# A change to a kernel

A Trainium2 kernel in Tile. Each change is traced through the code before it is run; then its result is given, and at the end why.

## The inputs

From the reference program:

~~~python
D_MODEL = 2048
BATCH = 1
SEQ = 512
DEPTH = 1
DEC_BATCH = 8
DEC_SEQ = 8
PAST_LEN = 512
PAGE_SIZE = 128
RET_HEADS = 4
RET_DK = 256
RET_DV = 256
RET_WIDTH = RET_HEADS * RET_DV
RET_CHUNK = 128
NSA_HEADS = 16
NSA_KV = 4
NSA_REP = NSA_HEADS // NSA_KV
HEAD_DIM = 64
NSA_WIDTH = NSA_HEADS * HEAD_DIM
CMP_LEN = 32
CMP_STRIDE = 16
CMP_HIDDEN = 256
SEL_BLK = 64
SEL_TOPK = 16
WINDOW = 512
WIN_QBLK = 128
SEL_QBLK = 32
SCALE = HEAD_DIM ** -0.5
D_MIX = RET_WIDTH + NSA_WIDTH
SPLITS = (RET_HEADS * RET_DK, RET_HEADS * RET_DK, RET_WIDTH, RET_WIDTH, NSA_WIDTH, 6 * NSA_KV * HEAD_DIM, 3 * NSA_HEADS)
D_IN = sum(SPLITS)
D_FF = 5632
CONV_W = 3
EPS = 1e-6
kernel_name = 'retnet_nsa_hymba_convffn_step'
_drawn_inputs = setup_inputs
def setup_inputs(seed: int = 0) -> dict:
    key = jax.random.key(seed)
    ks = iter(jax.random.split(key, 32))
    def nrm(shape, scale):
        return jax.random.normal(next(ks), shape, jnp.float32) * scale
    n_pages = PAST_LEN // PAGE_SIZE
    n_used = DEC_BATCH * n_pages
    n_pool = n_used + max(1, n_used // 4)
    win_buf = min(WINDOW, PAST_LEN)
    L = DEPTH
    return {
        'x_prompt': nrm((BATCH, SEQ, D_MODEL), 1.0),
        'x_sample': nrm((DEC_BATCH, DEC_SEQ, D_MODEL), 1.0),
        'cache_kv': nrm((L, n_pool, PAGE_SIZE, 4, NSA_KV, HEAD_DIM), 1.0),
        'cache_win': nrm((L, DEC_BATCH, win_buf, 2, NSA_KV, HEAD_DIM), 1.0),
        'state_ret': nrm((L, DEC_BATCH, RET_HEADS, RET_DK, RET_DV), 0.5),
        'state_conv': nrm((L, DEC_BATCH, CONV_W - 1, 2 * D_FF), 1.0),
        'page_table': jax.random.permutation(next(ks), n_pool)[:n_used].reshape(DEC_BATCH, n_pages).astype(jnp.int32),
        'g_attn': 1.0 + nrm((L, D_MODEL), 0.1),
        'w_in': nrm((L, D_MODEL, D_IN), D_MODEL ** -0.5),
        'q_norm': 1.0 + nrm((L, HEAD_DIM), 0.1),
        'k_norm_cmp': 1.0 + nrm((L, HEAD_DIM), 0.1),
        'k_norm_slc': 1.0 + nrm((L, HEAD_DIM), 0.1),
        'k_norm_win': 1.0 + nrm((L, HEAD_DIM), 0.1),
        'cmp_pe': nrm((L, 2, CMP_LEN, HEAD_DIM), 0.5),
        'cmp_w1': nrm((L, 2, CMP_LEN, HEAD_DIM, CMP_HIDDEN), (CMP_LEN * HEAD_DIM) ** -0.5),
        'cmp_b1': nrm((L, 2, CMP_HIDDEN), 0.01),
        'cmp_w2': nrm((L, 2, CMP_HIDDEN, HEAD_DIM), CMP_HIDDEN ** -0.5),
        'cmp_b2': nrm((L, 2, HEAD_DIM), 0.01),
        'ret_gn': 1.0 + nrm((L, RET_HEADS, RET_DV), 0.1),
        'w_out': nrm((L, D_MIX, D_MODEL), D_MIX ** -0.5),
        'g_ffn': 1.0 + nrm((L, D_MODEL), 0.1),
        'w_up': nrm((L, D_MODEL, 2 * D_FF), D_MODEL ** -0.5),
        'conv_w': nrm((L, CONV_W, 2 * D_FF), CONV_W ** -0.5),
        'conv_b': nrm((L, 2 * D_FF), 0.01),
        'w_down': nrm((L, D_FF, D_MODEL), D_FF ** -0.5),
    }
def setup_inputs(seed=0):
    import zlib
    import numpy as np
    out = dict(_drawn_inputs(seed))
    spreads = {}
    factors = {'q_norm': 3.494, 'k_norm_cmp': 8.0, 'cmp_b1': 8.0, 'cmp_b2': 8.0, 'conv_b': 8.0}
    for name, (base, spread) in spreads.items():
        noise = np.random.default_rng([zlib.crc32(name.encode()), seed]).standard_normal(out[name].shape)
        drawn = base * np.exp(spread * noise) if base else spread * noise
        out[name] = __import__('jax').numpy.asarray(drawn.astype(out[name].dtype))
    for name, factor in factors.items():
        out[name] = (out[name] * factor).astype(out[name].dtype)
    return out
~~~

## The kernel

This version passes the check below. Parts that the changes do not touch are left out, as marked.

~~~python
from collections import deque
from contextlib import ExitStack
import numpy as np
import concourse.bass as bass
from concourse import mybir
from concourse.bass import ds
F32 = mybir.dt.float32
F32R = mybir.dt.float32r
I32 = mybir.dt.int32
AF = mybir.ActivationFunctionType
ALU = mybir.AluOpType
AX = mybir.AxisListType
PSUM = bass.MemoryType.PSUM
DRAM = bass.MemoryType.DRAM
NT = 576
NP = 512
HB = 288
# ... lines 18 to 22 left out
PSB = {"fa": 4, "zp": 2}
# ... lines 24 to 26 left out
class Stream:
# ... lines 28 to 41 left out
    def add(self, key, ap, shape, sub):
        if key not in self.raws:
            self.raws[key] = (ap, shape)
            self.raw_order.append(key)
        self.chunks.append((key, sub))
        self.last_use[key] = len(self.chunks) - 1
        return len(self.chunks) - 1
# ... lines 49 to 51 left out
        t = self.k.wpool.tile([128] + list(shape), F32, name="raw", tag="raw", bufs=self.raw_bufs)
# ... lines 53 to 67 left out
        src = sub(self.raw_tiles[key])
# ... lines 69 to 90 left out
    def get(self, j):
        if j >= self.prepped:
            self.prep_to(j + 1)
        if j >= self.split:
            self._lo()
        return self.parts.pop(j)
# ... lines 97 to 101 left out
class Clock:
    def __init__(self):
        self.at = {"pe": 0.0, "dve": 0.0, "act": 0.0, "pool": 0.0, "sync": 0.0}
# ... lines 105 to 107 left out
    def issue(self, eng, outs, ins, cost, dma=0.0):
# ... lines 109 to 111 left out
        for x in ins:
            t = max(t, self.written.get(x, -1e9) + 180)
        for x in outs:
            t = max(t, self.read.get(x, -1e9) + 180)
        self.at[eng] = t + cost
# ... lines 117 to 119 left out
        for x in ins:
            self.read[x] = max(self.read.get(x, 0.0), end)
# ... lines 122 to 136 left out
    def ready(self, *tiles):
        return max([self.written.get(t.tensor.name, 0.0) for t in tiles], default=0.0)
# ... lines 139 to 186 left out
class ActCost:
    def __init__(self):
        self.table = None
    def __call__(self, f, a, kw):
        fn = a[2] if len(a) > 2 else kw.get("func")
        c = 1.0 * _n(a[0]) + (110 if kw.get("accum_out") is not None else 10)
# ... lines 193 to 205 left out
class Pool:
    def __init__(self, pool, clock, bufs):
        self.pool, self.clock, self.bufs, self.rings = pool, clock, bufs, {}
    def tile(self, shape, dtype, name, tag=None, bufs=None):
        kw = {} if bufs is None else {"bufs": bufs}
        t = self.pool.tile(shape, dtype, name=name, **({} if tag is None else {"tag": tag}), **kw)
        ring = self.rings.setdefault(tag or name, deque())
        ring.append(t.tensor.name)
        if len(ring) > (bufs or self.bufs):
            old, c = ring.popleft(), self.clock
            c.read[t.tensor.name] = max(c.read.get(old, 0.0), c.written.get(old, 0.0))
        return t
class Thread:
    def __init__(self, gen, time, last):
        self.gen, self.time, self.last, self.eng, self.done = gen, time, last, "pe", False
class Kern:
    def __init__(self, tc, a):
# ... lines 223 to 227 left out
        self.slots = {}
        self.held = set()
    def pool(self, es, name, bufs=1, **kw):
# ... lines 231 to 239 left out
        while not all(t.done for t in ths):
            yield WAIT
    def step(self, th):
        k = self.clock
        while True:
# ... lines 245 to 269 left out
            elif isinstance(d, tuple):
# ... lines 271 to 315 left out
    def split_ps(self, hi, lo, src, p):
        self.held.add(p.tensor.name)
        return self.spawn(self._split(hi, lo, src, p), first=True)
    def split_sb(self, hi, lo, src):
        return self.spawn(self._split(hi, lo, src), first=True)
    def _split(self, hi, lo, src, p=None):
# ... lines 322 to 338 left out
    def ps(self, tag):
        if tag == "zp":
            t = self.psum.tile([128, 1024], F32, name=tag, tag=tag, bufs=PSB[tag])
            self.slots.setdefault(tag, deque(maxlen=PSB[tag])).append(t.tensor.name)
            return t
        i = min(range(PSB[tag]), key=lambda i: self.bank_free(tag, i))
        t = self.psum.tile([128, 512], F32, name=tag, tag=f"{tag}{i}", bufs=1)
        self.slots[tag, i] = t.tensor.name
        return t
    def bank_free(self, tag, i):
        s = self.slots.get((tag, i))
        if s is None:
            return i - 10.0
        if s in self.held:
            return 1e18
        return max(self.clock.read.get(s, 0.0), self.clock.written.get(s, 0.0))
    def slot_free(self, tag):
        if tag == "fa":
            return min(self.bank_free(tag, i) for i in range(PSB[tag]))
        s = self.slots.get(tag, ())
        if len(s) < PSB[tag]:
            return 0.0
        return max(self.clock.read.get(s[0], 0.0), self.clock.written.get(s[0], 0.0))
    def want(self, tag, hold=False):
# ... lines 363 to 366 left out
        if hold:
            self.held.add(t.tensor.name)
        return t
    def done(self, t):
        self.held.discard(t.tensor.name)
    def zp(self):
        free = self.slot_free("zp")
        t = self.ps("zp")
        self.clock.read[t.tensor.name] = free
        return t
    @staticmethod
    def halves(ps):
        return ps.rearrange("p (a b) -> p a b", a=2)[:, :, :HB]
# ... lines 380 to 384 left out
    def gemm(self, tiles, on_kt=None, before=None, ahead=None):
        outs = [self.zp() for _ in tiles]
        nq = len(tiles[0][0])
        for q in range(nq):
            parts = [self.st.get(t[0][q]) for t in tiles]
            for i in range(4):
                if before:
                    before(tiles[0][2][4 * q + i])
                for t, o, (hi, lo) in zip(tiles, outs, parts):
# ... lines 394 to 402 left out
                    for n, (w, x, m) in enumerate(passes):
                        for h in range(2):
                            self.mm(o[:m, 512 * h:512 * h + HB], w[:, i, :m], x[:, HB * h:HB * h + HB],
# ... lines 406 to 460 left out
        p = self.ps("fa")
# ... lines 462 to 464 left out
        p = self.ps("fa")
# ... lines 466 to 492 left out
    def x_tile(self, kt):
# ... lines 494 to 496 left out
        p = self.ps("fa")
        for t in range(4):
            self.tr(p[:, 128 * t:128 * t + 128], x[:, t, 128 * i:128 * i + 128])
        if i == 0:
            if self.px:
                self.done(self.px)
            self.px = self.ps("fa")
            self.held.add(self.px.tensor.name)
# ... lines 505 to 522 left out
        src, o = (x[:, t], self.ss[:, t, b:b + 1]) if t < 4 else (d, self.ssd[:, b:b + 1])
# ... lines 524 to 536 left out
    def x_rstd(self, r):
        p = self.ps("fa")
        for t in range(4):
            self.tr(p[:, 128 * t:128 * t + 128], r[:, t:t + 1].to_broadcast([128, 128]))
        self.act(self.rstd[:, :NP], p)
        pd = self.ps("fa")
        self.tr(pd[:, :64], r[:64, 4:5].to_broadcast([64, 128]))
        self.act(self.rstd[:, NP:], pd[:, :64])
# ... lines 545 to 549 left out
    def ev(self, ps, M=128, scale=None):
        z = self.z()
        r = self.h2(self.rstd[:M])
# ... lines 553 to 558 left out
    def gates_done(self, ps):
# ... lines 560 to 564 left out
        tt(z[:48], z[:48], self.rstd[:48], ALU.mult)
# ... lines 566 to 633 left out
    def kv_done(self, kind, gp, ps):
# ... lines 635 to 643 left out
        elif kind in ("k_cmp", "v_cmp"):
# ... lines 645 to 892 left out
    def att_group(self, pool, st, g, dc, blk):
# ... lines 894 to 896 left out
        def load(kind, n):
# ... lines 898 to 901 left out
            elif kind == "q":
# ... lines 903 to 914 left out
        for i, (kind, n) in enumerate(items):
# ... lines 916 to 926 left out
            elif kind == "q":
# ... lines 928 to 1053 left out
    def att_values(self, pool, st, g, r, half, spans, P, m, ths):
# ... lines 1055 to 1118 left out
        if all(st.get((("mix", g, i), "n")) == 4 for i in range(2)):
# ... lines 1120 to 1232 left out
        add = lambda c0, c1, col: self.nc.vector.tensor_tensor_reduce(
            out=P[:, pc + c0:pc + c1], in0=p[:, c0:c1], in1=bias[:, pc + c0:pc + c1], scale=1.0,
            scalar=-3e38, op0=ALU.add, op1=ALU.max, accum_out=m[:, col:col + 1])
# ... lines 1236 to 1442 left out
        of = pool.tile([128, 2, NP], F32, name="of", tag="of")
# ... lines 1444 to 1621 left out
    def xload(self, ot, pool, tags):
        if ot < 16:
            x = pool.tile([128, NT], F32, name="xr", tag=tags[ot % 2])
            self.nc.sync.dma_start(out=x, in_=self.xT[ot])
            return x
    def part_done(self, ot, ps, x):
        h = self.z("hx")
        self.nc.vector.tensor_tensor(self.h2(h), self.halves(ps), self.h2(x), ALU.add)
        self.nc.gpsimd.dma_start(out=self.xT[ot], in_=h)
    def out_done(self, ot, ps, x):
        nc = self.nc
        i = ot % 8
        h = x
        nc.vector.tensor_tensor(self.h2(h), self.halves(ps), self.h2(x), ALU.add)
        nc.gpsimd.dma_start(out=self.xT[ot], in_=h)
        X = self.z("X")
        nc.vector.scalar_tensor_tensor(X, h, self.vec[:, 16 + ot:17 + ot], self.rstd, op0=ALU.mult, op1=ALU.mult)
# ... lines 1639 to 1644 left out
        first, second = X[:, :HB], X[:, HB:]
        parts = {}
        if ot < 8:
            t = self.z("T12")
            self.sub(t[:, :HB], second, first)
            parts = {"B11": first, "T1": t[:, :HB]}
            self.halfway = X, t
        else:
            X0, t = self.halfway
            u = self.z("T34")
            self.sub(t[:, HB:], second, t[:, :HB])
            self.sub(u[:, HB:], first, t[:, HB:])
            self.sub(u[:, :HB], second, X0[:, HB:])
            parts = {"B21": first, "T4": u[:, HB:], "T2": t[:, HB:], "B22": second, "T3": u[:, :HB]}
            if ot == 15:
                parts = {n: parts[n] for n in ("T4", "B21", "T2", "T3", "B22")}
                square()
        for n, src in parts.items():
            self.act(self.B[n][0][i // 4][:, i % 4], src)
        def rest():
# ... lines 1665 to 1667 left out
            if ot < 15:
                square()
        self.rest = rest
    def second_norm(self):
        def use(i, r):
            c, r = (slice(NP, NT), r[:, 64:128]) if i else (slice(0, NP), r)
            self.nc.vector.tensor_copy(self.rstd[:, c], r)
        yield from self.norms([self.ssq], NT, self.ones, 2048, use, self.xroot)
    def ffn_consts(self):
        nc, a = self.nc, self.a
        pool = self.fpool
        self.cw = pool.tile([128, 4, 88], F32, name="cw", tag="cw")
        for j in range(4):
# ... lines 1681 to 1686 left out
            nc.vector.tensor_copy(self.cw[:, j], p[:, :88])
            yield 0
        self.prev = pool.tile([128, 88, 16], F32, name="prev", tag="prev")
        src = self.rows_by_tile.rearrange("f r p -> (f r) p")
        for i in range(11):
# ... lines 1692 to 1696 left out
            nc.vector.tensor_copy(self.prev[:, 8 * i:8 * i + 8].rearrange("p a b -> p (a b)"), p[:, :128])
            yield 0
    PRODUCTS = {"P1": ("A11", "B11", 0), "P6": ("S2", "T2", 1), "P5": ("S1", "T1", 2), "P7": ("S3", "T3", 1),
                "P2": ("A12", "B21", 0), "P3": ("S4", "B22", 2), "P4": ("A22", "T4", 1)}
    ORDER = ("P1", "P6", "P5", "P7", "P2", "P3", "P4")
    ORDER0 = ("P1", "P4", "P2", "P5", "P6", "P3", "P7")
    PLACES = {"A22": (0, 8), "A12": (2,), "A21": (4, 10), "S2": (6,)}
# ... lines 1704 to 1706 left out
        src = self.w_up[1024 * k:1024 * k + 1024, c:c + 128].rearrange("(k p) c -> p k c", p=128)
        if name == "A11":
            t = self.wpool.tile([128, 8, 128], F32, name="raw", tag="raw", bufs=2)
# ... lines 1710 to 1718 left out
    def wsum(self, f, name):
        w = self.W
        out, x, y, op = {"S1": ("A21", "A21", "A22", ALU.add), "S2": (None, "S1", "A11", ALU.subtract),
                         "S3": ("A11", "A22", "S2", ALU.subtract), "S4": ("S2", "A12", "S2", ALU.subtract)}[name]
# ... lines 1723 to 1729 left out
        for src in self.W[f, self.PRODUCTS[self.sequence(f)[i]][0]]:
# ... lines 1731 to 1734 left out
        for n, (hi, src) in enumerate(self.parts):
# ... lines 1736 to 1749 left out
    def bank(self, b):
        return self.Z[b][:, :HB]
    def u_part(self, s, half, src):
        tt = self.nc.vector.tensor_tensor
        U, r = self.U[s], self.rstd
        if half == 0:
            tt(U[:, 2:2 + HB], src, r[:, :HB], ALU.mult)
        else:
            n = NP - HB
            tt(U[:, 2 + HB:2 + NP], src[:, :n], r[:, HB:NP], ALU.mult)
# ... lines 1760 to 1762 left out
    def u_prev(self, f, s):
        d = self.U[s][:, NP + 2:FW].rearrange("p (b i) -> p b i", i=10)
        self.nc.gpsimd.tensor_copy(d[:, :, 0:2], self.prev[:, 44 * s + f].rearrange("p (b r) -> p b r", b=8))
    def copies(self, f, i):
        p = self.sequence(f)[i]
        if p == "P1":
            z = self.z("su")
            self.s1, self.u2 = z[:, :HB], z[:, HB:]
            self.s = self.s1
            self.act(self.s1, self.bank(0))
        elif p == "P4" and f == 0:
            z = self.z("s4")
            self.s, self.p4 = z[:, :HB], z[:, HB:]
            self.act(self.p4, self.bank(1))
        elif p == "P5" and f == 0:
            self.c5 = self.z("c5")[:, :HB]
            self.act(self.c5, self.bank(2))
    def evict(self, f, i):
# ... lines 1781 to 1784 left out
        elif p == "P6":
            tt(self.u2, self.bank(1), self.s, ALU.add)
        elif p == "P7":
            u3 = self.z("u3")[:, :HB]
# ... lines 1789 to 1796 left out
        elif p == "P2":
            self.u_part(0, 0, self.bank(0))
            self.u_prev(f, 0)
        elif p == "P3":
            tt(self.u2, self.bank(2), self.u2, ALU.add)
            self.u_part(0, 1, self.u2)
        elif p == "P4":
            tt(self.s1, self.bank(1), self.s1, ALU.add)
            self.u_part(1, 0, self.s1)
    def tap(self, f, s):
        U, c, w = self.U[s], 44 * s + f, self.cw
        self.act(self.C[s], U[:, 2:FW], AF.Identity, scale=w[:, 2, c:c + 1], bias=w[:, 3, c:c + 1])
    def taps(self, f, s):
        t, U, c, w = self.C[s], self.U[s], 44 * s + f, self.cw
        for j in range(2):
            self.nc.vector.scalar_tensor_tensor(t, U[:, j:j + FW - 2], w[:, j, c:c + 1], t, op0=ALU.mult, op1=ALU.add)
    def gate(self, f):
        nc = self.nc
        A, B = self.C
        g = self.z("g")
        nc.vector.tensor_tensor(g[:, :NP], A[:, :NP], B[:, :NP], ALU.mult)
        d = lambda t: bass.AP(tensor=t.tensor, offset=t[:, NP + 2:NP + 3].offset, ap=[t.ap[0], [10, 8], [1, 8]])
        nc.vector.tensor_tensor(g[:, NP:NT].rearrange("p (b t) -> p b t", b=8), d(A), d(B), ALU.mult)
        nc.gpsimd.dma_start(out=self.gd[:, f], in_=g)
    def keep_tail(self, f, s):
        U = self.U[s]
        if f % 7 == 0:
            self.cst[s] = self.fpool.tile([128, 18, 7], F32, name="cst", tag=f"cst{s}", bufs=1)
        tail = bass.AP(tensor=U.tensor, offset=U[:, NP:NP + 1].offset, ap=[U.ap[0], [10, 9], [1, 2]])
        self.nc.gpsimd.tensor_copy(self.cst[s][:, :, f % 7].rearrange("p (k r) -> p k r", r=2), tail)
    def convolve(self, f, i):
        if f < 0:
            return
        if i == 0:
            self.tap(f, 0)
        elif i == 1:
            self.tap(f, 1)
            self.taps(f, 0)
            for s in range(2):
                self.keep_tail(f, s)
            if f % 7 == 6 or f == 43:
                for s in range(2):
                    self.spawn(self.tails(f, s))
        elif i == 2:
            self.act(self.C[0], self.C[0], AF.Silu)
        elif i == 3:
            self.taps(f, 1)
        elif i == 4:
            self.gate(f)
    LATE = {0: ((0, "S1"),), 1: ((0, "S2"),), 2: ((0, "S3"),), 3: ((0, "S4"),), 5: ((1, "S1"),), 6: ((1, "S2"),)}
    SUMS = {0: ((0, "S3"),), 2: ((0, "S4"),), 5: ((1, "S1"),), 6: ((1, "S2"),)}
    LOADS = {1: ("A11",), 2: ("A21", "A22"), 4: ("A12",)}
    def before_slot(self, f, i):
        parts = self.parts
        after = (f, i - 1) if i else (f - 1, 6)
# ... lines 1852 to 1854 left out
        elif i == 6:
            self.st.prep_to(2)
        if after[0] >= 0:
            self.copies(*after)
            if i == 4 or i == 0:
                self.evict(*after)
        if n[0] < 44:
            self.second_parts()
        if after[0] >= 0 and i not in (0, 4):
            self.evict(*after)
        self.convolve(f - 1, i)
        for df, name in (self.SUMS if f else self.LATE).get(i, ()):
            if f + df < 44:
                self.wsum(f + df, name)
        if f < 43:
            for name in self.LOADS.get(i, ()):
                self.weights(f + 1, name)
        elif i in (1, 4):
            self.st.load()
        return parts
    def tails(self, f, s):
        nc, a = self.nc, self.a
        n = f % 7 + 1
        yield self.cst[s]
        p = yield from self.want("fa", hold=True)
        self.tr(p[:126, :128], self.cst[s].rearrange("p k j -> p (k j)"))
        t = self.z("ct")[:126, :128]
        yield "act", p
        self.act(t, p[:126, :128])
        self.done(p)
        d = self.dram(f"ct{f}{s}", (126, 128))
        nc.gpsimd.dma_start(out=d, in_=t)
        cols = slice((44 * s + f - n + 1) * 128, (44 * s + f + 1) * 128)
        d = d.rearrange("(k j) p -> k j p", j=7)[:, :n]
        for rows, dst in ((slice(0, 2), a["conv_prompt"][0, 0]),
                          (slice(2, 18), a["conv_sample"][0].rearrange("b r c -> (b r) c"))):
            nc.gpsimd.dma_start(out=dst[:, cols].rearrange("k (j p) -> k j p", p=128), in_=d[rows])
    def operand(self, name, n, half):
        return self.bpool.tile([128, 4, HB], F32R, name=name + n, tag=f"{name}{n}{half}")
    def load_first(self, h):
        hi, lo = [self.operand(("B11", "T2")[h], n, 0) for n in "hl"]
        x = lo.bitcast(F32)
        self.nc.sync.dma_start(out=x, in_=self.gd[:, 0:4, HB * h:HB * h + HB])
        self.gs.append((hi, lo))
        return [lambda: self.split(hi, lo, x)]
    def build(self, c):
        names = [name for _, name, _ in (self.PRODUCTS[p] for p in self.ORDER)]
        B = self.B = {name: [self.operand(name, n, c % 2) for n in "hl"] for name in names}
        x = {name: B[name][1].bitcast(F32) for name in names}
        k = 8 * c - 4
        for name, kt, h in (("B11", k, 0), ("T1", k, 1), ("B22", k + 4, 1), ("B21", k + 4, 0)):
            self.nc.sync.dma_start(out=x[name], in_=self.gd[:, kt:kt + 4, HB * h:HB * h + HB])
        first = lambda n, c, src: self.act(B[n][0][:, c], src)
        second = lambda n, c, src: self.sub(B[n][1][:, c], src, B[n][0].bitcast(F32)[:, c])
        todo, t = [], {}
        def temp(n, c, p, q):
            t[n] = self.z("t")[:, :2 * HB].rearrange("p (k c) -> p k c", k=2)
            self.sub(t[n], p, q)
            first(n, c, t[n])
        def steps(c):
            b11, b12, b21, b22 = [x[n][:, c] for n in ("B11", "T1", "B21", "B22")]
            yield lambda: temp("T3", c, b22, b12)
            yield lambda: (temp("T1", c, b12, b11), second("T3", c, t["T3"]))
            yield lambda: (temp("T2", c, b22, t["T1"]), second("T1", c, t["T1"]))
            yield lambda: (second("T2", c, t["T2"]), self.sub(t["T2"], b21, t["T2"]), first("T4", c, t["T2"]))
            yield lambda: second("T4", c, t["T2"])
        for c in (slice(0, 2), slice(2, 4)):
            todo += steps(c)
        al = slice(0, 4)
        todo[8:8] = [lambda: (first("B11", al, x["B11"]), first("B21", al, x["B21"]))]
        todo += [lambda: (second("B11", al, x["B11"]), first("B22", al, x["B22"])),
                 lambda: second("B21", al, x["B21"]), lambda: second("B22", al, x["B22"])]
        return todo, B
    def down_weights(self, n, part):
        if n >= 40:
            return
        r, c = 512 + 1024 * (n // 8), 256 * (n % 8) + 128 * part
        src = self.w_down[r:r + 1024, c:c + 128].rearrange("(k p) c -> p k c", p=128)
        if part == 0:
            t = self.wpool.tile([128, 8, 128], F32, name="raw", tag="raw", bufs=2)
            self.nc.sync.dma_start(out=t, in_=src)
            self.V[n, "A11"], self.V[n, "A12"] = t[:, :4], t[:, 4:]
        else:
# ... lines 1938 to 1943 stand in the diff
        if n >= 40:
            return
        v = self.V
        out, x, y, op = {"S1": ("A21", "A21", "A22", ALU.add), "S2": (None, "S1", "A11", ALU.subtract),
                         "S3": ("A11", "A22", "S2", ALU.subtract), "S4": ("S2", "A12", "S2", ALU.subtract)}[name]
        v[n, name] = v[n, out] if out else self.vblock(name.lower())
        self.nc.vector.tensor_tensor(v[n, name], v[n, x], v[n, y], op)
    def down_first(self, t):
        if t < 280:
            src = self.V[t // 7, self.PRODUCTS[self.ORDER[t % 7]][0]]
            hi = self.wpool.tile([128, 4, 128], F32R, name="whi", tag="whi", bufs=4)
            self.act(hi, src)
            self.vs[t] = hi, src
    def down_second(self, t):
        if t < 280:
            hi, src = self.vs[t]
            lo = self.wpool.tile([128, 4, 128], F32R, name="wlo", tag="wlo", bufs=4)
            self.sub(lo, src, hi.bitcast(F32))
            self.vs[t] = hi, lo
    def down_product(self, t, B):
        _, name, bank = self.PRODUCTS[self.ORDER[t % 7]]
        first = t % 7 < 3
        o = self.bank(bank)
        hi, lo = self.vs.pop(t)
        bhi, blo = B[name]
        for n, (w, x) in enumerate(((hi, bhi), (hi, blo), (lo, bhi))):
            for kt in range(4):
                self.mm(o, w[:, kt], x[:, kt], first and n == 0 and kt == 0, n == 2 and kt == 3, skip_group_check=True)
                if kt % 2:
                    self.pump()
    def down_evict(self, t):
        n, p = t // 7, self.ORDER[t % 7]
        c, j = n // 8, n % 8
        add = lambda out, x: self.nc.vector.tensor_tensor(out, x, out, ALU.add)
        Y = self.Y[j] if j < 7 else None
        bank = self.bank(self.PRODUCTS[p][2])
        a, b = [[self.hT[2 * j + m][:, HB * h:HB * h + HB] for h in range(2)] for m in range(2)]
        if p == "P1":
            if Y is None:
                for x in (a[1], b[1], b[0]):
                    add(x, bank)
            elif c == 0:
                self.act(Y, bank)
            else:
                add(Y, bank)
            return
        add({"P6": a[1], "P3": a[1], "P5": b[1], "P7": b[1], "P2": a[0], "P4": b[0]}[p], bank)
        if c == 4:
            if p in ("P6", "P5", "P2") and j < 7:
                add({"P6": a[1], "P5": b[1], "P2": b[0]}[p], Y)
            elif p in ("P3", "P4"):
                self.spawn(self.store_y(2 * j + (p == "P4")))
    def load_h(self, ot):
        t = self.hT[ot] = self.place(ot, name="hT")
        self.nc.sync.dma_start(out=t, in_=self.xT[ot])
    def store_y(self, ot):
        nc, a = self.nc, self.a
        h = self.hT[ot]
        p = yield from self.want("fa")
        for t in range(4):
            self.tr(p[:, 128 * t:128 * t + 128], h[:, 128 * t:128 * t + 128])
        yt = self.z("yt")[:, :512].rearrange("p (a b) -> p a b", a=4)
        self.act(yt, p.rearrange("p (a b) -> p a b", a=4))
        yield 0
        p = yield from self.want("fa")
        self.tr(p[:64, :128], h[:, NP:NT])
        yd = self.z("yd")[:64, :128]
        nc.vector.tensor_copy(yd, p[:64, :128])
        c = slice(128 * ot, 128 * ot + 128)
        nc.sync.dma_start(out=a["y_prompt"][0, :, c].rearrange("(t p) c -> p t c", p=128), in_=yt)
        nc.sync.dma_start(out=a["y_sample"].rearrange("b t d -> (b t) d")[:, c], in_=yd)
        yield 0
    def run(self):
        tc, nc, a = self.tc, self.nc, self.a
        with ExitStack() as es:
            pool = lambda n: self.pool(es, n)
            self.dpool = es.enter_context(tc.tile_pool(name="scr", bufs=1, space=DRAM))
            self.psum = es.enter_context(tc.tile_pool(name="ps", bufs=1, space=PSUM))
            self.cpool = pool("consts")
            self.wpool = pool("w")
# ... lines 2024 to 2056 left out
            self.rstd = self.cpool.tile([128, NT], F32, name="rstd")
            with ExitStack() as xs:
# ... lines 2059 to 2067 left out
                def before(kt):
# ... lines 2069 to 2076 left out
                    elif kt % 4 == 2:
# ... lines 2078 to 2105 left out
            for n, (p, ids) in enumerate(jobs):
# ... lines 2107 to 2114 left out
                elif p[0] == "gates":
                    self.add_post(self.gates_done(ps))
                elif p[0] == "q":
                    self.add_post(self.q_done(p[1], ps))
                else:
                    self.add_post(self.ret_done(p[1], *p[2], ps))
            x = [self.xload(ot, pp, ("cos", "sin")) for ot in range(2)]
            for ot in range(16):
                ps, = self.gemm([(outs[0][ot], 128, list(range(8, 16)), self.mixs)], before=self.mixed)
                self.part_done(ot, ps, x.pop(0))
                x.append(self.xload(ot + 2, pp, ("cos", "sin")))
            self.drain()
            mid.close()
            lower.close()
            self.finish(es, late, w_down)
    def background(self):
        yield from self.compress()
        yield from self.attend()
        yield from self.decode()
        yield from self.retention()
    def finish(self, es, outs, w_down):
        nc, a = self.nc, self.a
        self.fpool = self.pool(es, "ffn", side="right")
        self.bpool = self.pool(es, "big", side="right")
        self.spawn(self.ffn_consts())
        self.cst, self.ssq, self.W = [None, None], None, {}
        self.B = {name: [[self.operand(name, n, half) for half in range(2)] for n in "hl"]
                  for _, name, _ in self.PRODUCTS.values()}
        order = [o for i in range(8) for o in (i, i + 8)]
        def xload(n):
            if n < 16:
                x = self.z("xr")
                nc.sync.dma_start(out=x, in_=self.xT[order[n]])
                return x
        def free(kt):
            if kt == 0:
                self.weights(0, "A11")
                self.weights(0, "A22")
            elif kt in (1, 2):
                self.weights(0, ("A12", "A21")[kt - 1])
            elif kt == 6:
                self.U = [self.place(12 + s, (128, FW), "u") for s in range(2)]
                for U in self.U:
                    nc.gpsimd.memset(U[:, 0:2], 0.0)
            elif kt == 7:
                self.C = [self.place(14 + s, (128, FW - 2), "C") for s in range(2)]
                self.first_parts(0, 0)
                self.second_parts()
        def later(kt):
            if kt == 4 and self.rest:
                self.rest()
                self.rest = None
        x, self.rest = xload(0), None
        for n, ot in enumerate(order):
            last = n == 15
            ps, = self.gemm([(outs[ot], 128, list(range(8)), self.mixs)],
                            on_kt=lambda kt: (later(kt), last and free(kt)), before=self.mixed)
            nx = xload(n + 1)
            self.out_done(ot, ps, x)
            x = nx
        self.rest()
        norm = self.spawn(self.second_norm(), first=True)
        self.Z = [self.zp(), self.zp(), self.ps("fa")]
        self.held.add(self.Z[2].tensor.name)
        self.gs, self.hT = [], {}
        self.gd = self.dram("gd", (128, 44, NT))
        self.st = Stream(self, 2, 4)
        downs = self.add_down(w_down, 0)
        self.w_down = w_down
        win = a["win_sample"].rearrange("l b t k g d -> (l b) t (k g d)")
        todo = []
        for f in range(44):
            for i in range(7):
                if f == 0 and i == 3:
                    self.until(lambda: norm.done and not self.threads)
                parts = self.before_slot(f, i)
                if i > 3 and todo:
                    todo.pop(0)()
                self.product(f, i, parts)
                if f == 43 and i in (0, 1):
                    todo += self.load_first(i)
            if 2 <= f < 18:
                b, t = (f - 2) // 2, 252 * (f % 2)
                nc.gpsimd.dma_start(out=win[b, t:t + 252],
                                    in_=a["cache_win"][0, b, 8 + t:260 + t].rearrange("t k g d -> t (k g d)"))
# ... lines 2200 to 2207 stand in the diff
    def down(self, downs):
# ... lines 2209 to 2217 stand in the diff
            o = self.zp()
            for kt in range(4):
                for n, (w, x) in enumerate(((hi, 0), (lo, 0), (hi, 1))):
                    for h in range(2):
                        self.mm(o[:, 512 * h:512 * h + HB], w[:, kt], self.gs[h][x][:, kt],
                                kt == 0 and n == 0, kt == 3 and n == 2)
# ... lines 2224 to 2265 stand in the diff
        ids = []
        for o2 in range(8):
            ap = w[512 * c:512 * c + 512, 256 * o2:256 * o2 + 256].rearrange("(k p) c -> p k c", p=128)
            for s in range(2):
                ids.append(self.st.add(("down", c, o2), ap, (4, 256), lambda t, s=s: t[:, :, 128 * s:128 * s + 128]))
        return ids
def constants():
    f = np.float32
    c = {"c_ident": np.eye(128, dtype=f)}
    ls = np.arange(128, dtype=f) * (f(1) / f(127))
    ls[-1] = 1
    inv = f(1) / np.power(10000.0, ls.astype(np.float64)).astype(f)
    pos = np.concatenate([np.arange(NP), np.tile(NP + np.arange(8), 8)]).astype(f)
    ang = (pos[None] * inv[:, None]).astype(f).astype(np.float64)
    c["c_cos"], c["c_sin"] = np.cos(ang).astype(f), np.sin(ang).astype(f)
    q = np.arange(128)[:, None]
    d = q - (np.arange(512)[None] - 384)
    c["c_dist"] = np.where(d >= 0, d, 1e33).astype(f)
    n = np.arange(32)
    d = (128 * np.arange(4)[None, :, None] + q[:, :, None]) - (16 * n + 31)[None, None, :]
    c["c_distc"] = np.where((d >= 0) & (n < 31)[None, None, :], d, 1e33).astype(f)
    c["c_blk"] = (np.arange(128)[:, None] // 32 == np.arange(4)[None]).astype(f)
    slope = np.repeat(np.exp2(-8.0 * np.arange(1, 17) / 16).astype(f), 8)[:, None]
    t = np.tile(np.arange(8), 16)[:, None]
    pages, new = 512 + t - np.arange(512)[None], t - np.arange(8)[None]
    cm = 512 + t - (16 * n + 31)[None]
    b = lambda dist, ok: np.where(ok, -slope * dist.astype(f), f(-1e30)).astype(f)
    c["c_bdec"] = np.concatenate([b(pages, pages >= 0), b(new, new >= 0), b(cm, (cm >= 0) & (n < 31)[None]),
                                  b(new, new >= 0), b(pages, pages < 512)], 1)
    g = np.array(GAM)
    d = np.arange(512)[None] - np.arange(128)[:, None]
    c["c_dret"] = np.stack([np.where(d >= 0, x ** np.maximum(d, 0).astype(np.float64), 0.0) for x in g]).astype(f)
    r = np.arange(128)
    zeta = np.stack([np.stack([x ** (511.0 - (128 * j + r)) for j in range(4)] + [x ** (7.0 - r % 8)], 1)
                     for x in g], 1)
    bm = ((r % 64)[:, None] // 8 == np.arange(8)[None])
    i = np.arange(64)
    xi = np.broadcast_to(np.stack([x ** (i % 8 + 1.0) for x in g])[None], (128, 4, 64))
    same = (i[:, None] // 8 == i[None] // 8) & (i[None] >= i[:, None])
    dm = np.stack([np.where(same, x ** np.maximum(i[None] - i[:, None], 0).astype(np.float64), 0.0) for x in g], 1)
    dm = np.concatenate([dm, dm])
    c["c_ret"] = np.concatenate([zeta.reshape(128, 20), bm.reshape(128, 8), xi.reshape(128, 256),
                                 dm.reshape(128, 256)], 1).astype(f)
    return {k: np.ascontiguousarray(v) for k, v in c.items()}
_INS = ['x_prompt', 'x_sample', 'cache_kv', 'cache_win', 'state_ret', 'state_conv', 'page_table', 'g_attn', 'w_in',
        'q_norm', 'k_norm_cmp', 'k_norm_slc', 'k_norm_win', 'cmp_pe', 'cmp_w1', 'cmp_b1', 'cmp_w2', 'cmp_b2',
        'ret_gn', 'w_out', 'g_ffn', 'w_up', 'conv_w', 'conv_b', 'w_down']
_OUTS = [('y_prompt', (1, 512, 2048)), ('y_sample', (8, 8, 2048)), ('kv_prompt', (1, 1, 512, 4, 4, 64)),
         ('kv_sample', (1, 8, 8, 4, 4, 64)), ('win_prompt', (1, 1, 512, 2, 4, 64)),
         ('win_sample', (1, 8, 512, 2, 4, 64)), ('ret_prompt', (1, 1, 4, 256, 256)),
         ('ret_sample', (1, 8, 4, 256, 256)), ('conv_prompt', (1, 1, 2, 11264)), ('conv_sample', (1, 8, 2, 11264))]
def kernel(**inputs):
    import concourse.bacc as _bacc
    import concourse.tile as _tile
    from concourse.bass_utils import run_bass_kernel_spmd as _run
    nc = _bacc.Bacc("TRN2", target_bir_lowering=False, num_devices=1, dynamic_dma_scratch_size=8192)
    arrays, aps = {}, {}
    for name, x in [(n, np.ascontiguousarray(inputs[n])) for n in _INS] + list(constants().items()):
        arrays[name] = x
        aps[name] = nc.dram_tensor(name, x.shape, mybir.dt.from_np(x.dtype), kind="ExternalInput").ap()
    for name, shape in _OUTS:
        aps[name] = nc.dram_tensor(name, shape, F32, kind="ExternalOutput").ap()
    with _tile.TileContext(nc) as tc:
        Kern(tc, aps).run()
    r = _run(nc, [arrays], core_ids=[0])
    return tuple(r.results[0][name] for name, _ in _OUTS)
~~~

## The check

Each version is built for the chip and then run in the instruction-level simulator with its race detector on. The run must end, and the outputs must be finite and agree with the reference within bounds. A version can fail by a data race, a semaphore race, a deadlock, NaN or inf, wrong values, a read of memory that it has not written, or a refusal by the build. The simulator fills memory that was never written with NaN and refuses most reads of bytes that still belong to an earlier tile. Tile gives a tile its slot at its first write; tiles of one tag take their slots in the order in which the code first writes them, while other ready work may be reordered; a deadlock over slots is found when the kernel is built. The race detector takes semaphore waits and drains, with what follows from them, as order. Queue order serves between TensorE's matmuls and transposes, except in the row-tile case below; on another engine it does not order a compute instruction's write after an earlier compute instruction's read, whatever the distance. It also counts as data races, when nothing orders them, two engines on one PSUM bank and 32-partition quadrant, reads included; two matmuls from different row tiles of one tiling mode into one bank and quadrant; and two Pool instructions in which different Q7 cores both read or both write the same 16 partitions, the cores being counted from each operand's start partition. A wait on an engine's compute instruction covers its earlier compute instructions. Most reads of SBUF or PSUM bytes last written under another tensor's name are refused, padding included.

## Change 1, to the kernel above

~~~diff
--- before.py
+++ after.py
@@ -1938,6 +1938,8 @@
             for k in range(2):
                 t = self.V[n, f"A2{k + 1}"] = self.vblock(f"a2{k + 1}")
                 self.nc.sync.dma_start(out=t, in_=src[:, 4 * k:4 * k + 4])
+            t = self.V[n, "S1"] = self.V[n, "A21"]
+            self.nc.gpsimd.dma_start(out=t, in_=src[:, 4:], accum_op=ALU.add)
     def vblock(self, name):
         return self.z(name)[:, :512].rearrange("p (k c) -> p k c", k=4)
     def down_sum(self, n, name):
@@ -2200,8 +2202,6 @@
         while todo:
             todo.pop(0)()
         self.evict(43, 6)
-        for i in range(5):
-            self.convolve(43, i)
         self.done(self.Z[2])
         self.down(downs)
         self.drain()
@@ -2209,9 +2209,6 @@
         for ot in range(2):
             self.load_h(ot)
         self.V, self.vs = {}, {}
-        Y4 = self.fpool.tile([128, 4, HB], F32, name="Y4", tag="prev")
-        Y1 = self.fpool.tile([128, HB], F32, name="Y1", tag="cw")
-        self.Y = [Y4[:, i] for i in range(4)] + [self.rstd[:, :HB], self.rstd[:, HB:], Y1]
         todo, B = self.build(1)
         for ot in range(16):
             hi, lo = self.st.get(downs[ot])
@@ -2224,42 +2221,51 @@
                     if n < 2:
                         self.pump()
             self.st.prep_to(downs[ot] + 5)
+            for i in ((0, 1), (2, 3, 4))[ot] if ot < 2 else ():
+                self.convolve(43, i)
             h = self.h2(self.hT[ot])
             self.nc.vector.tensor_tensor(h, self.halves(o), h, ALU.add)
             if ot + 2 < 16:
                 self.load_h(ot + 2)
             if 0 < ot < 15:
                 todo.pop(0)()
-            if ot == 11:
-                self.down_weights(0, 1)
-            elif ot == 13:
-                self.down_weights(0, 0)
-            elif ot == 14:
-                self.down_sum(0, "S1")
-                self.down_first(0)
-                self.down_sum(0, "S2")
-                self.down_second(0)
-                self.down_first(1)
-        self.down_second(1)
-        self.Z = [self.zp(), self.zp(), self.ps("fa")]
-        self.held.add(self.Z[2].tensor.name)
+            if ot in (11, 12):
+                self.down_weights(ot - 11, 1)
+            elif ot in (13, 14):
+                self.down_weights(ot - 13, 0)
+        Y4 = self.fpool.tile([128, 4, HB], F32, name="Y4", tag="prev")
+        Y1 = self.fpool.tile([128, HB], F32, name="Y1", tag="cw")
+        self.Y = [Y4[:, i] for i in range(4)] + [self.rstd[:, :HB], self.rstd[:, HB:], Y1]
+        self.down_sum(0, "S2")
+        for t in range(2):
+            self.down_first(t)
+        self.down_second(0)
+        A, C = self.zp(), self.ps("fa")
+        self.held.add(C.tensor.name)
+        bs = self.zp(), self.ps("fa")
+        self.held.add(bs[1].tensor.name)
         for t in range(280):
             n, i = t // 7, t % 7
             if t % 56 == 0 and t:
                 B = nextB
-            if t % 56 == 0 and t < 224:
-                todo, nextB = self.build(2 + t // 56)
+            if i == 6:
+                self.down_sum(n + 1, "S2")
             self.down_first(t + 2)
             if t:
                 self.down_evict(t - 1)
-            self.down_second(t + 2)
-            for m, name in {0: ((n, "S3"),), 2: ((n, "S4"),), 4: ((n + 1, "S1"),), 5: ((n + 1, "S2"),)}.get(i, ()):
+            if i == 0:
+                self.Z = [A, bs[n % 2], C]
+            self.down_second(t + 1)
+            for m, name in {0: ((n, "S3"),), 2: ((n, "S4"),)}.get(i, ()):
                 self.down_sum(m, name)
+            if t % 56 == 0 and t < 224:
+                todo, nextB = self.build(2 + t // 56)
             if n % 8 and i in (3, 6) and todo:
                 todo.pop(0)()
-            if i == 1:
-                self.down_weights(n + 1, 1)
-                self.down_weights(n + 1, 0)
+            if i == 5:
+                self.down_weights(n + 2, 0)
+            elif i == 6:
+                self.down_weights(n + 2, 1)
             self.down_product(t, B)
         self.down_evict(279)
     def add_down(self, w, c):
~~~

### Trace

1. The diff, hunk by hunk.
- Hunk 1, `down_weights` part 1: `V[n,"S1"]` becomes an alias of the `a21` tile. A GpSimd DMA with `accum_op=ALU.add` adds `src[:, 4:]` from DRAM onto it.
- Hunk 2, `finish`: the five `convolve(43, i)` calls before `down` are removed.
- Hunk 3, `down`: `Y4` (tag `prev`), `Y1` (tag `cw`) and `self.Y` leave the top. `build(1)` stays there.
- Hunk 4, first loop: `convolve(43, ·)` runs at `ot` 0 and 1. Weights for n = 0 and 1 load at `ot` 11 to 14. `Y4` and `Y1` are made after the loop. PSUM becomes `A`, `C` and two `bs` banks.
- Hunk 4, second loop: S2 moves to `i == 6`, `down_second` looks one ahead, `build` moves later, and weights load two blocks ahead.

2. Does `build(1)` read `gd` columns that are not yet written? `k = 8 * c - 4` = 4, so the loads cover `gd[:, 4:8]` and `gd[:, 8:12]`. `gate(f)` writes `self.gd[:, f]` during iteration f + 1 through `self.convolve(f - 1, i)`, so these are long written. Column 43 now comes from `gate(43)` at `ot == 1`. Its first reader is `build(5)`, with k = 36 and `kt:kt + 4` up to 40:44, at t = 168. The write precedes the read in the trace.

3. Does the moved `convolve(43, ·)` still find its operands? It reads `U`, `C` and `cw`.
- `U[s] = self.place(12 + s, ...)` and `C[s] = self.place(14 + s, ...)`.
- `load_h(ot)` takes `self.place(ot, name="hT")`.
- Places 0 to 2 are taken before the end of `convolve` at `ot == 1`, and place 3 just after it.
- Place 12 is first taken at `ot == 10`, by `load_h(ot + 2)`.

The last reads of `U` and `C` (`taps(43, 1)`, `gate(43)`) are traced at `ot == 1`, well ahead of that. The body of `place` is left out.

4. Tags `prev` and `cw`. `taps(43, 1)` reads `self.cw` at `ot == 1`. `Y1` with tag `cw` is now created after the 16-trip loop and first written in `down_evict` by `self.act(Y, bank)` for j = 6, which comes after the last `cw` read. `prev` is last read by `u_prev`, in `evict(43, ·)`. `rstd`, reused as `Y[4]` and `Y[5]`, is last read in `u_part` at `evict(43, 6)`. All three reuses follow their last readers.

5. `tails(43, s)` is spawned at `ot == 0` and takes an `fa` bank through `want("fa", hold=True)`. `self.done(self.Z[2])` has run by then, and the first loop uses only `zp`. A bank is free and `pump()` runs in the loop.

6. Is the accumulating DMA legal and ordered? The Trainium skill, "DMA: Bandwidth & Descriptors", states that accumulate during a DMA is a GpSimd (SWDGE) feature. It also warns that an accumulate beside another access of the same bytes loses writes unless it waits for the earlier DMA's semaphore. The earlier access is `self.nc.sync.dma_start(out=t, in_=src[:, 4 * k:4 * k + 4])` with k = 0, into the same tile. Both are traced as writes of one Tile tile, so Tile places the completion wait. Both sides are F32 and shaped [128, 4, 128], with no cast and no repeated element. The result is A21 + A22, the value `down_sum("S1")` gave in place before.

7. Are the sums ready for their readers? `down_first(t + 2)` reads the A-operand of `ORDER[(t+2) % 7]`:
- i = 0 reads P5, S1(n).
- i = 1 reads P7, S3(n), made at i = 0.
- i = 2 reads P2, A12.
- i = 3 reads P3, S4(n), made at i = 2.
- i = 4 reads P4, A22.
- i = 5 reads A11(n+1).
- i = 6 reads S2(n+1), made by `down_sum(n + 1, "S2")` on the line above.

Weights for n + 1 were loaded at i = 5 and 6 of block n − 1, or at `ot` 12 and 14 for n = 1. At n = 39 the guards `n >= 40` and `t < 280` return early.

8. Do in-place sums overwrite a source that `down_second` still needs? `down_second(t + 1)` reads `src` again.
- S3 overwrites A11(n) at i = 0. `down_second(7n)` ran at t = 7n − 1, or before the loop for n = 0.
- S4 overwrites S2(n) at i = 2. `down_second(7n+1)` ran at i = 0, and S3 read S2 at i = 0.

Product t has `hi` from t − 2 and `lo` from t − 1. Three `whi` and two `wlo` tiles are live, against `bufs=4`.

9. Tag `raw`, `bufs=2`: can the load of block n + 2 wait in a cycle? It is issued at i = 5 of block n and needs the slot of block n. The last reader of that tile is `down_second(7n+4)` on A12 at i = 3 (S3 sits in A11 and is last read at i = 2). The slot is released before the load. For blocks 0 and 1 at `ot` 13 and 14, the slots belong to stream tiles. `prep_to(downs[ot] + 5)` has covered chunk 15 by `ot == 11`. The stream's `_lo` timing is left out.

10. The `z` tiles now live longer. `a21` and `a22` of block n + 2 are allocated at i = 6 of block n.
- Still live then are `a21` and `a22` of n + 1, `s2(n+1)` and at most one build temporary.
- `a22(n)` was last read at i = 5, and `s2(n)` at i = 4.
- `a22(n+2)` stays live until i = 5 of block n + 2. About five or six other `z` calls fall in that span (two `s2`, two weight tiles, temporaries), and more in the last chunk with `yt` and `yd`.

If more `z` tiles must be live at once than their tag has slots, a later tile waits on a release behind it, which is a build deadlock. The definition of `z` and its `bufs` are left out, so this cannot be decided from the printed lines.

11. PSUM banks. `A` and `bs[0]` take the two `zp` slots, and `C` and `bs[1]` are held `fa` banks. `C` is held before the second `ps("fa")`, so `bank_free` returns 1e18 for it and a different bank is chosen. Two `fa` banks remain for `store_y`.
- t = 7: `down_evict(6)` (P4, bank 1) runs before `self.Z = [A, bs[n % 2], C]`, so it reads `bs[0]`, where block 0 accumulated.
- t = 279: `down_evict(279)` reads `bs[1]` for n = 39, which matches.
- The `first = t % 7 < 3` start flags hit three distinct banks per block.

12. The moved `build`. At t = 56, `B = nextB` precedes `build(3)`, which takes parity 1, the set last read by product 55. Each `todo` holds 10 + 1 + 3 = 14 entries. The pops at `n % 8` nonzero and i in (3, 6) give 7 × 2 = 14, and the first loop pops at `ot` 1 to 14. The last pop, at t = 55, precedes the swap at t = 56.

13. Weighing. Data flow, bank choice, `raw` slots and tag reuse close on printed lines. The riskiest new access is the accumulating GpSimd DMA onto `a21`. It is closed by `t = self.V[n, "S1"] = self.V[n, "A21"]`, which makes it a tracked write of the same tile after the sync load. The open point is the slot count of `z` under the longer lifetimes, which would give a deadlock if short. No printed line shows a fault, so the version is expected to pass.

Verdict before the run: it passes the check (chance of passing: 60 in 100).

### Result

The version passed the check. It also gave the right result on a Trainium2 chip.

## Why change 1 passed

A near version deadlocked:

~~~text
DeadlockException: Deadlock detected!
Tile raw_31265 (needed by I-31266, InstDMACopy from kernel.py::158) is waiting for a slot of tag 'raw' (without tag= or offset=, a tile's tag is its name) of pool 'w' (bufs=2); all of that tag's slots are held by raw_30983, raw_31132.
Tile fa_31022 (needed by I-31193, InstMatmult from kernel.py::158) is waiting for a slot of tag 'fa2' of pool 'ps' (bufs=1); all of that tag's slots are held by fa_31020.
If the tiles on a line above must be live at the same time, raise bufs= for their tag or give some of them another tag.
  line 2334, in kernel: with _tile.TileContext(nc) as tc:
~~~

From that version to this one:

~~~diff
--- before.py
+++ after.py
@@ -2210,7 +2210,4 @@
             self.load_h(ot)
         self.V, self.vs = {}, {}
-        Y4 = self.fpool.tile([128, 4, HB], F32, name="Y4", tag="prev")
-        Y1 = self.fpool.tile([128, HB], F32, name="Y1", tag="cw")
-        self.Y = [Y4[:, i] for i in range(4)] + [self.rstd[:, :HB], self.rstd[:, HB:], Y1]
         todo, B = self.build(1)
         for ot in range(16):
@@ -2237,4 +2234,7 @@
             elif ot in (13, 14):
                 self.down_weights(ot - 13, 0)
+        Y4 = self.fpool.tile([128, 4, HB], F32, name="Y4", tag="prev")
+        Y1 = self.fpool.tile([128, HB], F32, name="Y1", tag="cw")
+        self.Y = [Y4[:, i] for i in range(4)] + [self.rstd[:, :HB], self.rstd[:, HB:], Y1]
         self.down_sum(0, "S2")
         for t in range(2):
@@ -2242,7 +2242,7 @@
         self.down_second(0)
         A, C = self.zp(), self.ps("fa")
+        self.held.add(C.tensor.name)
         bs = self.zp(), self.ps("fa")
-        for t in (C, bs[1]):
-            self.held.add(t.tensor.name)
+        self.held.add(bs[1].tensor.name)
         for t in range(280):
             n, i = t // 7, t % 7
~~~

The change asks for two long-lived `fa` banks at once. The rule comes from the code: `ps` takes the bank with the smallest `bank_free`, each bank is its own tag with `bufs=1`, and only a name in `self.held` returns `1e18`. A fresh, unheld tile has no clock entry, so `bank_free` gives 0.0 and its bank looks the freest.

In the near version both `ps("fa")` calls ran before either hold, so `bs[1]` was given the tag of `C`. The message shows this: `fa_31022` waits for tag `fa2`, held by `fa_31020`. The two numbers leave room for one tile between them, as the `zp` call does between `C` and `bs[1]`. The diff also moves `Y4` and `Y1`, but the message names neither of their tags. `C` serves P5 and P3 in all 40 blocks, while `bs[1]` is first written at t = 8, so the slot cannot be released in time. The `raw` line is likely a consequence: `raw_31265` needs a slot whose readers sit behind the stalled matmul. The passing version has the same `raw` loads with `bufs=2`.

The line that keeps this version right is `self.held.add(C.tensor.name)`, placed before `bs = self.zp(), self.ps("fa")`. The original `down` took a single `fa` bank there and held it at once, so no second pick could collide.

The trace in hindsight. Step 11 decided it: `C` is held before the second `ps("fa")`. Step 13 ranked the accumulating DMA as riskiest; the near run points to the hold instead.

Step 10 is false in "two `s2`": one falls in that span, `s2(n+2)`. `s2(n+1)` precedes the load and `s2(n+3)` follows i = 5. Step 7's "`ot` 12 and 14 for n = 1" holds for n + 1 = 1, that is n = 0.

Steps 3, 9 and 10 rested on left-out `place`, `prep_to` and `z`; step 6 assumed Tile's wait. The build settles the `z` and `raw` slot doubts, and the race detector found no unordered pair at the accumulate.

To carry over. When a change takes several long-lived `bufs=1` PSUM tiles from a chooser that picks the earliest-free bank, run the chooser by hand for each call. Check that each tile is marked held before the next pick, since an unwritten tile scores as free.
